# Two transformer layers, MoBA then MLA attention, each with gated feed-forward

A Trainium2 kernel in Tile, and a series of changes to it. Each change is traced through the code, then its result is given.

The kernel keeps the activations feature-major in `xT` and streams every weight matrix through `Stream`: DMAs fill `raw` tiles, ScalarE (VectorE for the very first piece) copies a piece to its high part, and VectorE forms the low part by subtraction. Each quantum in `quanta` consumes one split piece with TensorE products of high and low parts, accumulated in PSUM. Work such as norms, rotations, softmax and evacuation is attached to quantum numbers by `at`, `first` and `first_in`, so it is issued between matmul bursts in a fixed code order. Dependencies on tiles order the engines, and pools with a set number of slots per tag bound how far any stage can run ahead.

## The kernel

This version passes the check below. Parts that the changes do not touch are left out, as marked.

~~~python
import math
from contextlib import ExitStack
import numpy as np
import concourse.bass as bass
import concourse.tile as tile
from concourse import mybir
from concourse._compat import with_exitstack
F32 = mybir.dt.float32
F32R = mybir.dt.float32r
BF16 = mybir.dt.bfloat16
AF = mybir.ActivationFunctionType
ALU = mybir.AluOpType
PSUM = bass.MemoryType.PSUM
P = 128
S = 256
D = 2048
NT = S // P
KD = D // P
H = 16
DFF = 5632
NF = DFF // P
EPS = 1e-6
FAR = 1e30
MOBA_SCALE = 128 ** -0.5
MLA_SCALE = 192 ** -0.5
KVN = 288
C_AN, C_FN, C_GQA, C_GKVA, C_GQN, C_GKN, C_CW = 0, 32, 64, 68, 72, 73, 74
C_CB = C_CW + 6 * NF
C_END = C_CB + 2 * NF
T_MC, T_MS, T_LC, T_LS = 0, 64, 128, 256
T_END = 384
G_Q, G_K, G_QR, G_KR = 0, 32, 64, 128
G_END = 192
AHEAD_UNITS = 6
AHEAD_PIECES = 4
SINGLE_UNITS = 8
WO_OPEN = 8
ROOM = 64
BY_TOKEN, BY_FEATURE = (8, 8), (24, 56)
H_START = 8
H_TILES = 0, 4, 16
class Halves:
    def __init__(self, tiles):
        self.tiles = tiles
    def __getitem__(self, at):
        p, k, s = at
        i = int(k >= H_TILES[1])
        return self.tiles[i][p, k - H_TILES[i], s]
class Stream:
    def __init__(self, nc, raw_pool, part_pool, units, starts):
        self.starts = starts
        self.nc, self.raw_pool, self.part_pool = nc, raw_pool, part_pool
        self.units = units
        self.pieces = [(u, i, n) for u, (_, k, n) in enumerate(units) for i in range(k)]
        self.raw, self.parts = {}, {}
        self.loaded = self.split_to = 0
    def load(self, upto):
        while self.loaded < min(upto, len(self.units)):
            u = self.loaded
            src, k, n = self.units[u]
            t = self.raw_pool.tile([P, 2 * 512], F32, name="raw")
            step = n if u < SINGLE_UNITS else k * n
            for c in range(0, k * n, step):
                self.nc.sync.dma_start(t[:, c : c + step], src[:, c : c + step])
            self.raw[u] = t
            self.loaded += 1
    def begin(self, load_x):
        ends = {1: 3, 3: 5, 5: 8, 8: 12, 11: 16}
        load_x(0, 1)
        at = 1
        for u in range(AHEAD_UNITS):
            src, k, n = self.units[u]
            self.raw[u] = t = self.raw_pool.tile([P, 2 * 512], F32, name="raw")
            for i in range(k):
                queue = self.nc.scalar if u == i == 0 else self.nc.sync
                queue.dma_start(t[:, i * n : (i + 1) * n], src[:, i * n : (i + 1) * n])
                end = ends.get(u * k + i, at)
                if end > at:
                    load_x(at, end)
                    at = end
        self.loaded = AHEAD_UNITS
    def split(self, upto):
        while self.split_to < min(upto, len(self.pieces)):
            i = self.split_to
            u, j, n = self.pieces[i]
            self.load(u + AHEAD_UNITS)
            w = self.raw[u][:, j * n : (j + 1) * n]
            b, c = self.starts(u, j)
            hi = self.part_pool.tile([P, 512 + ROOM], F32R, name="whi")[:, b : b + max(n, 512)]
            lo = self.part_pool.tile([P, 512 + ROOM], F32R, name="wlo")[:, c : c + max(n, 512)]
            if i == 0:
                self.nc.vector.tensor_copy(hi[:, :n], w)
            else:
                self.nc.scalar.copy(hi[:, :n], w)
            self.nc.vector.tensor_tensor(
                lo[:, :n], w, hi[:, :n].bitcast(F32), op=ALU.subtract
            )
            self.parts[i] = (hi, lo, n)
            self.split_to += 1
    def take(self, i):
        return self.parts.pop(i)
@with_exitstack
def trunk(ctx: ExitStack, tc: tile.TileContext, a, out):
    nc = tc.nc
    const = ctx.enter_context(tc.tile_pool(name="const", bufs=1))
    keep = ctx.enter_context(tc.tile_pool(name="keep", bufs=1))
    raw_pool = ctx.enter_context(tc.tile_pool(name="raw", bufs=AHEAD_UNITS))
    part_pool = ctx.enter_context(tc.tile_pool(name="parts", bufs=AHEAD_PIECES + 1))
    small = ctx.enter_context(tc.tile_pool(name="small", bufs=4))
    ps_acc = ctx.enter_context(tc.tile_pool(name="ps_acc", bufs=4, space=PSUM))
    ps_tp = ctx.enter_context(tc.tile_pool(name="ps_tp", bufs=2, space=PSUM))
    ps_sc = ctx.enter_context(tc.tile_pool(name="ps_sc", bufs=2, space=PSUM))
    dram = ctx.enter_context(tc.tile_pool(name="dram", bufs=2, space=bass.MemoryType.DRAM))
    ctx.enter_context(tc.manual_schedule())
    mm = nc.tensor.matmul
    def units_of(name, n=512):
        w = a[name]
        half = w.shape[2] // 2
        return [
            (w[u][:, c : c + half], half // n, n) for u in range(w.shape[0]) for c in (0, half)
        ]
    def grouped(name, per, g):
        return units_of(name)[2 * g * per : 2 * (g + 1) * per]
    units = []
    for g in range(4):
        for name in ("moba_wq", "moba_wk", "moba_wv"):
# ... lines 127 to 133 left out
    for g in range(4):
        names = ("mla_wkn", "mla_wqn", "mla_wv") if g else ("mla_wqn", "mla_wqr", "mla_wkn", "mla_wv")
        for name in names:
            units += grouped(name, 1, 1 if name == "mla_wqr" else g)
    units += units_of("mla_wo")
    units += units_of("ffn_gu1")
    units += units_of("ffn_down1")
    def starts(u, j):
        if units[u][2] > 512:
            return 0, 0
        return BY_TOKEN if u < 96 or 400 <= u < 444 else BY_FEATURE
    assert len(units) == 740
    ws = Stream(nc, raw_pool, part_pool, units, starts)
    att = ExitStack()
    att_pool = att.enter_context(tc.tile_pool(name="att", bufs=2))
    xT = keep.tile([P, KD, S], F32, name="xT")
    par = const.tile([P, C_END], F32, name="par")
    nc.gpsimd.dma_start(par[:, :C_CW], a["par"][:, :C_CW])
    ones = const.tile([P, 1], F32, name="ones")
    nc.gpsimd.memset(ones, 1.0)
    zeros = const.tile([P, 512], BF16, name="zeros")
    nc.vector.memset(zeros, 0.0)
    idle = ps_sc.tile([P, 512], F32, name="sc")
    for _ in range(12):
        mm(idle, zeros[:, :P], zeros, start=True, stop=True)
    ws.begin(lambda j0, j1: nc.sync.dma_start(xT[:, j0:j1, :], a["xT"][:, j0:j1, :]))
    warm = const.tile([P, 1], F32, name="warm")
    nc.scalar.activation(warm, ones, AF.Square)
    tab = const.tile([P, T_END], F32, name="tab")
    gains = const.tile([P, G_END], F32, name="gains")
    gcol = const.tile([P, 2], F32, name="gcol")
    mtab = att_pool.tile([P, 2, 2 * NT, 32], F32, name="mtab", bufs=1)
    def load_taps():
        nc.sync.dma_start(par[:, C_CW:], a["par"][:, C_CW:])
    def load_constants():
        nc.sync.dma_start(tab, a["tab"])
        for off, name in (
            (G_Q, "moba_gq"), (G_K, "moba_gk"), (G_QR, "mla_g_qr"), (G_KR, "mla_g_kr"),
# ... lines 172 to 178 left out
    def load_columns():
        for i, name in enumerate(("moba_gq", "moba_gk")):
            src = a[name]
            nc.sync.dma_start(
                gcol[:, i : i + 1], bass.AP(tensor=src.tensor, offset=src.offset, ap=[[1, P], [1, 1]])
            )
    ident = const.tile([P, P], F32, name="ident")
# ... lines 186 to 190 left out
    mhalf = const.tile([P, 64], F32, name="mhalf")
    nc.gpsimd.memset(mhalf, -0.5)
    mask = const.tile([P, 3 * P], F32, name="mask")
# ... lines 194 to 201 left out
    def at(q, f, *args):
        side.setdefault(q, []).append((f, args))
    def first(q, f, *args):
        ahead.setdefault(q, []).append((f, args))
    def first_in(q, rank, f, *args):
        leading.setdefault(q, [[], []])[rank].append((f, args))
    def add(f, *args):
        quanta.append((f, args))
        return len(quanta) - 1
    def tok_major(state, lhs, kt, k_last, t_hi, t_lo, n):
        if kt == 0:
            state["acc"] = [ps_acc.tile([P, 512], F32, name="acc") for _ in range(NT)]
        src = lhs()
        def product(t, part):
            c = (S if part == 2 else 0) + t * P
            mm(
                state["acc"][t][:, :n], src[:, kt, c : c + P], (t_lo if part == 1 else t_hi)[:, :n],
                start=kt == 0 and part == 0, stop=kt == k_last and part == 2,
            )
# ... lines 221 to 226 left out
    def open_bank(state):
        state["acc"] = ps_acc.tile([P, 512], F32, name="acc")
    def feat_major(state, rhs, k0, k_last, first, t_hi, t_lo, n, half=0):
        if first and half == 0 and "acc" not in state:
            open_bank(state)
        src = rhs()
        o = state["acc"][:, half * S : (half + 1) * S]
        for k in range(n // P):
            kt = k0 + k
            w_hi, w_lo = t_hi[:, k * P : (k + 1) * P], t_lo[:, k * P : (k + 1) * P]
            mm(o, w_hi, src[:, kt, :S], start=first and k == 0, stop=False, skip_group_check=True)
            mm(o, w_hi, src[:, kt, S:], start=False, stop=False, skip_group_check=True)
            mm(o, w_lo, src[:, kt, :S], start=False, stop=kt == k_last, skip_group_check=True)
    class Norm:
        def __init__(self, gain_col, spread):
            self.gain_col, self.spread = gain_col, spread
            self.h, self.sq = None, {}
        def high(self, j):
            if self.h is None:
                tiles = []
                for i in range(2):
                    k = H_TILES[i + 1] - H_TILES[i]
                    t = keep.tile([P, k * 2 * S + 64], F32R, name=f"h{i}")
# ... lines 250 to 253 left out
        def low(self, j):
            g = par[:, self.gain_col + j : self.gain_col + j + 1]
            hi, lo = self.h[:, j, :S], self.h[:, j, S:]
            nc.vector.scalar_tensor_tensor(
                lo, xT[:, j, :], g, hi.bitcast(F32), op0=ALU.mult, op1=ALU.subtract
            )
        def scaled(self, j):
            self.high(j)
            self.low(j)
        def square(self, j):
            if j == 0:
                self.acc = small.tile([P, S], F32, name="nacc", bufs=1)
                nc.scalar.activation(self.acc, xT[:, j, :], AF.Square)
            else:
                self.sq[j] = small.tile([P, S], F32, name="nsq", bufs=3)
                nc.scalar.activation(self.sq[j], xT[:, j, :], AF.Square)
        def total(self, j):
            if j:
                nc.vector.tensor_tensor(self.acc, self.acc, self.sq.pop(j), op=ALU.add)
        def plan(self, q, j):
            at(q, self.high, j)
            at(q, self.square, j)
            at(q + 1, self.low, j)
            at(q + 1, self.total, j)
        def now(self, j):
            self.high(j)
            self.square(j)
            self.low(j)
            self.total(j)
        def sums(self):
            self.rstd = column_rstd(self.acc, 1.0 / D)
        def rows(self):
            self.rstd_b = spread_rows(self.rstd) if self.spread else None
    def column_rstd(acc, inv_n):
        st = ps_tp.tile([P, 512], F32, name="tp")
        for t in range(NT):
            mm(st[:, t : t + 1], acc[:, t * P : (t + 1) * P], ones, start=True, stop=True)
        ms = small.tile([P, NT], F32, name="ms")
        nc.vector.tensor_scalar(ms, st[:, :NT], inv_n, EPS, op0=ALU.mult, op1=ALU.add)
        r = small.tile([P, NT], F32, name="rstd")
        nc.gpsimd.tensor_tensor(r, ms, mhalf[:, :NT], op=ALU.pow)
        return r
    def spread_rows(r):
        pb = ps_tp.tile([P, 512], F32, name="tp")
# ... lines 298 to 301 left out
        rb = small.tile([P, S], F32, name="rstd_b", bufs=1)
        nc.scalar.copy(rb, pb[:, :S])
        return rb
    def residual(state, j, half):
        nc.vector.tensor_tensor(
            xT[:, j, :], xT[:, j, :], state["acc"][:, half * S : (half + 1) * S], op=ALU.add
        )
    def store(j):
        nc.sync.dma_start(out[:, j, :], xT[:, j, :])
    def last_out(state, j, half):
        for t, queue in enumerate((nc.scalar, nc.sync)):
            s = slice(t * P, (t + 1) * P)
            o = half * S + t * P
            nc.vector.tensor_tensor(xT[:, j, s], xT[:, j, s], state["acc"][:, o : o + P], op=ALU.add)
            queue.dma_start(out[:, j, s], xT[:, j, s])
    def cross_out(srcs, b):
        w = b.shape[1] // P
        there = dram.tile([4, 32, 4, w * 32], F32, name=f"there{w}")
        to = b.rearrange("p (j n t c) -> p t n j c", j=4, t=len(srcs), c=32)
        for t, src in enumerate(srcs):
            nc.vector.transpose(to[:, t], src.rearrange("p (n j c) -> p n j c", j=4, c=32))
        for i in range(4):
            nc.sync.dma_start(
                there.rearrange("j a i m -> i a j m")[i],
                b[32 * i : 32 * (i + 1)].rearrange("a (j m) -> a j m", j=4),
            )
        return there
    def cross_in(dst, there):
        nc.sync.dma_start(dst, there.rearrange("j a i m -> (j a) (i m)"))
    class Heads:
        def __init__(self, state, n_heads, dh, gain, rot, tabs, scale, later=False):
            self.state, self.n, self.dh, self.gain, self.later = state, n_heads, dh, gain, later
            self.rot, self.tabs, self.scale = rot, tabs, scale
            self.sq = {}
        def evac(self):
            n, dh = self.n, self.dh
            if dh == P:
                self.x = att_pool.tile([P, NT, n, dh], F32, name="qk", bufs=2)
            else:
                self.x = att_pool.tile([P, NT, n, dh], F32, name="qr", bufs=1)
            self.ss = small.tile([P, NT, n], F32, name="ss")
# ... lines 343 to 349 left out
        def squared(self, t):
            if self.gain is not None:
                if t == 0:
                    self.blk = att_pool.tile([P, NT, 4 * P], F32, name="blk", bufs=1)
                sq = self.blk[:, t]
            else:
                sq = att_pool.tile([P, 16 * 32], F32, name="sq" if self.dh == P else "ro2", bufs=2)
            nc.scalar.activation(sq, self.x[:, t].rearrange("p n d -> p (n d)"), AF.Square)
            self.sq[t] = sq.rearrange("p (n d) -> p n d", n=self.n)
        def sums(self, t):
            nc.vector.tensor_reduce(
                out=self.ss[:, t], in_=self.sq[t], op=ALU.add, axis=mybir.AxisListType.X
            )
        def rstd(self):
            n = self.n
            ms = small.tile([P, NT * n], F32, name="hms")
            def times_scale(engine, x):
                x = x.rearrange("p (t n) -> p t n", n=n)
                r = self.scale()[:, :, None].to_broadcast([P, NT, n])
                engine.tensor_tensor(x, x, r, op=ALU.mult)
# ... lines 370 to 376 left out
            self.r = small.tile([P, NT * n], F32, name="hr")
# ... lines 378 to 380 left out
        def scaled(self, t):
            r = self.r[:, t * self.n : (t + 1) * self.n]
            nc.vector.tensor_tensor(
                self.x[:, t], self.x[:, t], r[:, :, None].to_broadcast([P, self.n, self.dh]),
                op=ALU.mult,
            )
        def rotate(self, t, stages=range(4)):
# ... lines 388 to 395 left out
            def over(s):
                return s[:, None, :].to_broadcast([P, n, s.shape[1]])
            def part(name):
                r = att_pool.tile([P, n * rot], F32, name=name, bufs=2)
                return r.rearrange("p (n r) -> p n r", n=n)
# ... lines 401 to 405 left out
            if 1 in stages:
                nc.vector.tensor_tensor(t2[:, :, :hf], x[:, :, hf:rot], over(st[:, :hf]), op=ALU.mult)
            if 2 in stages:
                nc.vector.tensor_tensor(t2[:, :, hf:], x[:, :, :hf], over(st[:, hf:]), op=ALU.mult)
            if 3 in stages:
                nc.vector.tensor_tensor(x[:, :, :rot], t1, t2, op=ALU.add)
        def cross(self, tag="blk", bufs=1):
            b = att_pool.tile([P, NT * 4 * P], F32, name="blk", tag=tag, bufs=bufs)
            self.there = cross_out([self.x[:, t].rearrange("p n d -> p (n d)") for t in range(NT)], b)
        def crossed(self):
            cross_in(self.x.rearrange("p t n d -> p (t n d)"), self.there)
        def heads_of(self):
            x = self.x.rearrange("p t n d -> p (t n d)")
            return x.rearrange("p (i m c) -> p m i c", i=4, c=32)
        def turned(self, dst, pair, i0):
            tp = ps_tp.tile([P, 512], F32, name="tp")
            flat = self.x.rearrange("p t n d -> p t (n d)")
            for i in range(2):
                for t in range(NT):
                    c = (i0 + i) * P
                    nc.tensor.transpose(
                        tp[:, (i * NT + t) * P : (i * NT + t + 1) * P], flat[:, t, c : c + P], ident
                    )
            pair["tp"] = tp
    def three(o, w_hi, w_lo, m_hi, m_lo, start, stop, **flags):
        mm(o, w_hi, m_hi, start=start, stop=False, **flags)
        mm(o, w_hi, m_lo, start=False, stop=False, **flags)
        mm(o, w_lo, m_hi, start=False, stop=stop, **flags)
    class Head:
        def __init__(self, h, qT, kT, v, i, oT, rope=None, pair=None):
            self.h, self.qT, self.kT, self.v, self.i = h, qT, kT, v, i
            self.oT, self.rope, self.pair = oT, rope, pair
            self.apart = rope is not None and h >= H // 2
        def scores(self):
            sc = ps_sc.tile([P, 512], F32, name="sc")
# ... lines 441 to 460 left out
        def biased(self):
            if self.pair:
                self.s_first, self.s_second = self.pair.scores_of(self.i % 2)
            else:
                self.s = att_pool.tile([P, 3 * P], F32, name="s", bufs=3)
                self.s_first, self.s_second = self.s[:, :P], self.s[:, P:]
            self.st = small.tile([P, 6], F32, name="sst")
# ... lines 468 to 471 left out
            def like(x, out):
                return x.rearrange("p (b s) -> p b s", b=2) if len(out.shape) == 3 else x
# ... lines 474 to 481 left out
        def exps(self):
            for k, x in enumerate((self.s_first, self.s_second)):
                nc.scalar.activation(
                    x, x, AF.Exp, bias=self.st[:, k : k + 1], scale=-1.0,
                    accum_out=self.st[:, 2 + k : 3 + k],
                )
        def normal(self):
            nc.vector.reciprocal(self.st[:, 4:6], self.st[:, 2:4])
            for k, x in enumerate((self.s_first, self.s_second)):
                nc.vector.tensor_scalar(x, x, self.st[:, 4 + k : 5 + k], None, op0=ALU.mult)
        def turn(self):
            tp = ps_tp.tile([P, 512], F32, name="tp")
            for c in range(3):
                nc.tensor.transpose(tp[:, c * P : (c + 1) * P], self.s[:, c * P : (c + 1) * P], ident)
            self.tp = tp
        def turned(self):
            pT = att_pool.tile([P, 2, S], F32R, name="pT", bufs=2)
            self.pT1 = att_pool.tile([P, P], F32, name="pT1", bufs=2)
# ... lines 500 to 503 left out
        def values(self):
            o = ps_sc.tile([P, 512], F32, name="sc")
# ... lines 506 to 513 left out
        def parted(self):
            oT = self.oT()
            hi, lo = oT[:, self.h, :S], oT[:, self.h, S:]
            nc.scalar.copy(hi, self.o[:, :S])
            nc.vector.tensor_tensor(lo, self.o[:, :S], hi.bitcast(F32), op=ALU.subtract)
        def plan(self, q, q_values, q_turn=None):
            q_turn = q_turn or q + 6
            at(q, self.scores)
            at(q, self.biased)
            late = self.rope is not None
            at(q + 1 + (late and q_turn == q + 6), self.exps)
            at(q + 2 + late + (late and q_turn == q + 6), self.normal)
            first_in(q_turn, 1, self.turn)
            first_in(q_turn, 1, self.turned)
            first_in(q_values, 0, self.values)
            first_in(q_values, 0, self.parted)
    class Pair:
        def __init__(self):
            self.s = self.pT = None
        def scores_of(self, t):
            if self.s is None:
                self.s = att_pool.tile([P, 6 * P], F32, name="s", bufs=2)
            blocks = self.s.rearrange("p (b s) -> p b s", b=6)
            return blocks[:, 2 * t], blocks[:, 2 * t + 1 : 5 + t : 3 - t]
        def cross(self):
            b = att_pool.tile([P, 6 * P], F32, name="sblk", bufs=1)
            self.there = cross_out([self.s], b)
        def crossed(self):
            cross_in(self.s, self.there)
        def turned(self):
            src = self.s.rearrange("p (i n c) -> p n i c", i=4, n=6)
            self.pT = att_pool.tile([P, 2, 2, S], F32R, name="pT", bufs=1)
            self.pT1 = att_pool.tile([P, 2, P], F32, name="pT1", bufs=1)
# ... lines 547 to 552 left out
        def turned_of(self, t):
            return (self.pT[:, 0, t], self.pT[:, 1, t]), self.pT1[:, t]
        def plan(self, heads, q, q_values):
            for hd in heads:
                at(q, hd.scores)
                at(q, hd.biased)
            for hd in heads:
                at(q + 1, hd.exps)
            for hd in heads:
                at(q + 2, hd.normal)
            at(q + 3, self.cross)
            at(q + 5, self.crossed)
            first_in(q_values - 2, 1, self.turned)
            for hd in heads:
                first_in(q_values, 0, hd.values)
                first_in(q_values, 0, hd.parted)
    n1 = Norm(C_AN, False)
    env = {}
    def moba_tiles(g):
        if g == 0:
            env["oT"] = att_pool.tile([P, H, 2 * S], F32R, name="oT", bufs=1)
        env["qT", g] = (
            att_pool.tile([P, 4, P], F32, name="q0"), att_pool.tile([P, 2, 4, P], F32R, name="q1"),
        )
        env["kT", g] = (
            att_pool.tile([P, 2, 2, P], F32, name="k0").rearrange("p b i s -> b p i s"),
            att_pool.tile([P, 2, 2, 2, S], F32R, name="k", bufs=1).rearrange("p b k i s -> b p k i s"),
        )
        env["v", g] = (
            att_pool.tile([P, 2, 512], F32R, name="v"), att_pool.tile([P, 512], F32, name="v1"),
        )
    def copied(dst, src, gain):
        if gain is None:
            nc.scalar.copy(dst, src)
        else:
            nc.scalar.activation(dst, src, AF.Copy, scale=gain)
    def rest_of(lo, src, hi, gain):
        if gain is None:
            nc.vector.tensor_tensor(lo, src, hi.bitcast(F32), op=ALU.subtract)
        else:
            nc.vector.scalar_tensor_tensor(
                lo, src, gain, hi.bitcast(F32), op0=ALU.mult, op1=ALU.subtract
            )
    def queries_out(dst, tp, i0, gain=None):
        q0, q1 = dst
        src = tp.rearrange("p (a t s) -> p a t s", a=2, t=NT)
# ... lines 599 to 601 left out
        rest_of(lo, src[:, :, 1], hi, gain)
    def keys_out(dst, tp, i0, gain=None):
        k0, k = dst
        src = tp.rearrange("p (a s) -> p a s", a=2)
# ... lines 606 to 617 left out
    def crossed_keys(dst, hs):
        k0, k = dst
        for b in range(2):
# ... lines 621 to 623 left out
            nc.vector.tensor_tensor(lo, src, hi.bitcast(F32), op=ALU.subtract)
            nc.scalar.copy(k0[b].rearrange("p n (i c) -> p n i c", c=32), src[:, 0::2])
    def evac_parts(state, key, scale):
        v0, v1 = env[key]
        hi, lo = v0[:, 0], v0[:, 1]
        first_, second = (state["acc"][t][:, :512] for t in range(NT))
        if scale is None:
            nc.scalar.copy(hi, first_)
            nc.vector.tensor_tensor(lo, first_, hi.bitcast(F32), op=ALU.subtract)
            nc.scalar.copy(v1, second)
            return
        r = scale()
        nc.scalar.activation(hi, first_, AF.Copy, scale=r[:, 0:1])
        nc.vector.scalar_tensor_tensor(
            lo, first_, r[:, 0:1], hi.bitcast(F32), op0=ALU.mult, op1=ALU.subtract
        )
        nc.scalar.activation(v1, second, AF.Copy, scale=r[:, 1:2])
    def plan_heads(q, hs, key, out, apart, total, rest):
        at(q, hs.evac)
        for t in range(NT):
            at(q + 1 + apart * t, hs.squared, t)
            at(q + total + apart * t, hs.sums, t)
        q += rest
        at(q, hs.rstd)
        for t in range(NT):
            at(q + 2 + 2 * t, hs.scaled, t)
            at(q + 3 + 2 * t, hs.rotate, t)
        at(q + 6, hs.cross)
        at(q + 8, hs.crossed)
        at(q + 17, lambda: out(env[key], hs))
    at(-1, n1.scaled, 0)
    def signed_gains():
        for s, f in (
            (gains[:, G_Q : G_Q + 32], MOBA_SCALE), (gcol[:, :1], MOBA_SCALE), (gains[:, G_QR : G_QR + 64], MLA_SCALE),
# ... lines 658 to 661 left out
        nc.vector.memset(gcol[:32], 1.0)
    def gained_moba(i):
        g = gains[:, 32 * i : 32 * (i + 1)]
        src = tab[:, : 4 * 32].rearrange("p (a r) -> p a r", r=32)
        def over(s):
            return s[:, None, :].to_broadcast([P, NT, s.shape[1]])
        nc.vector.tensor_tensor(mtab[:, i, :NT], src[:, :NT], over(g), op=ALU.mult)
        nc.vector.tensor_tensor(mtab[:, i, NT:, :16], src[:, NT:, :16], over(g[:, 16:]), op=ALU.mult)
        nc.vector.tensor_tensor(mtab[:, i, NT:, 16:], src[:, NT:, 16:], over(g[:, :16]), op=ALU.mult)
    at(9, load_constants)
    at(22, load_columns)
    at(30, signed_gains)
    for i in range(2):
        at(31 + 2 * i, gained_moba, i)
    at(64, load_taps)
    for g in range(4):
        for kind in "qkv":
            state = {"first": g == 0 and kind == "q"}
            for kt in range(KD):
                q = add(tok_major, state, lambda: n1.h, kt, KD - 1)
                if g == 0 and kind == "q" and kt + 1 < KD:
                    first(q + 1, n1.scaled, kt + 1)
                if g == 0 and kind == "k" and kt < 12:
                    for j in range(kt * 4 // 3, (kt + 1) * 4 // 3):
                        at(q, n1.square, j)
                        at(q + 1, n1.total, j)
            if g == 0 and kind == "q":
                at(q + 14, n1.sums)
            if kind == "q":
                at(q, moba_tiles, g)
            if kind == "v":
                at(q, evac_parts, state, ("v", g), lambda: n1.rstd)
                q_v = q
            else:
                i = "qk".index(kind)
                tabs = mtab[:, i].rearrange("p a r -> p (a r)"), 0, NT * 32
                hs = Heads(state, 4, P, kind, 32, tabs, lambda: n1.rstd, later=g == 0)
                plan_heads(q, hs, (("qT", "kT")[i], g), (crossed_queries, crossed_keys)[i],
                           *((0, 2, 3) if g else ((2, 5, 15), (0, 4, 6))[i]))
                q_k = q
        for b in range(2):
            pair = Pair()
            heads = [
                Head(
                    4 * g + i, lambda g=g: env["qT", g], lambda g=g: env["kT", g], lambda g=g: env["v", g],
                    i, lambda: env["oT"], pair=pair,
                )
                for i in (2 * b, 2 * b + 1)
            ]
            q0 = q_k + ((22, 28) if 0 < g < 3 else (22, 25) if g else (25, 29))[b]
            pair.plan(heads, q0, q0 + 14)
    def plan_wo(norm, order):
        states = {}
        seen = set()
        done = {}
        ready = []
        last = None
        for j, kq in order:
            pr = j // 2
            states.setdefault(pr, {})
            fresh = pr not in seen
            seen.add(pr)
            def work(t_hi, t_lo, n, j=j, kq=kq, pr=pr, fresh=fresh):
                if fresh:
                    open_bank(states[pr])
                feat_major(states[pr], lambda: env["oT"], 4 * kq, KD - 1, fresh, t_hi, t_lo, n, j % 2)
            last = add(work)
            done[j] = done.get(j, 0) + 1
            if done[j] == 4 and done.get(j ^ 1, 0) == 4:
                for jj in (j & ~1, j | 1):
                    at(last, residual, states[pr], jj, jj % 2)
                    ready.append((last, jj))
        nxt = 0.0
        for i, (q, jj) in enumerate(ready):
            nxt = max(nxt, q + 1)
            if i < KD - 2:
                norm.plan(int(nxt), jj)
                nxt += 2.5
            else:
                at(int(nxt) - 1, norm.now, jj)
        at(last + 3, norm.sums)
        at(last + 4, norm.rows)
        return last
# ... lines 745 to 747 left out
    def open_ffn(layer):
# ... lines 749 to 753 left out
        ffn["pool"] = ffn["stack"].enter_context(tc.tile_pool(name=f"ffn{layer}", bufs=2))
        ffn["a"] = ffn["pool"].tile([P, NF, 2 * S], F32R, name="a", bufs=1)
        ffn["g"] = [ffn["pool"].tile([P, S + 2], F32, name=f"g{i}", bufs=1) for i in range(2)]
        for g in ffn["g"]:
            nc.vector.memset(g[:, 0:2], 0.0)
    class FTile:
        def __init__(self, layer, j, norm):
            self.layer, self.j, self.norm = layer, j, norm
            self.gate, self.up = {}, {}
        def cw(self, i):
            c = C_CW + (self.layer * 3 + i) * NF + self.j
            return par[:, c : c + 1]
        def evac_gate(self):
            self.g = ffn["g"][self.j % 2]
            nc.vector.tensor_tensor(
                self.g[:, 2:], self.gate["acc"][:, :S], self.norm.rstd_b, op=ALU.mult
            )
        def conv_last(self):
            self.c = ffn["pool"].tile([P, S], F32, name="c")
# ... lines 773 to 776 left out
        def conv_rest(self):
            for i in (1, 0):
                nc.vector.scalar_tensor_tensor(
                    self.c, self.g[:, i : i + S], self.cw(i), self.c, op0=ALU.mult, op1=ALU.add
                )
        def silu(self):
            nc.scalar.activation(self.c, self.c, AF.Silu)
        def scaled(self):
            nc.vector.tensor_tensor(self.c, self.c, self.norm.rstd_b, op=ALU.mult)
        def product(self):
            nc.vector.tensor_tensor(self.c, self.c, self.up["acc"][:, :S], op=ALU.mult)
        def high(self):
            nc.scalar.copy(ffn["a"][:, self.j, :S], self.c)
        def low(self):
            a_ = ffn["a"]
            nc.vector.tensor_tensor(
                a_[:, self.j, S:], self.c, a_[:, self.j, :S].bitcast(F32), op=ALU.subtract
            )
    def plan_gate_up(layer, norm):
        for j in range(NF):
            f = FTile(layer, j, norm)
# ... lines 798 to 813 left out
    plan_gate_up(0, n2)
    n3 = Norm(C_AN + KD, False)
    def plan_down_feat(norm):
        for j in range(KD):
            st = {}
            for kq in range(NF // 4):
                q = add(lambda t_hi, t_lo, n, st=st, kq=kq: feat_major(
                    st, lambda: ffn["a"], 4 * kq, NF - 1, kq == 0, t_hi, t_lo, n))
            if norm is None and j == KD - 1:
                at(q, last_out, st, j, 0)
                return
            at(q, residual, st, j, 0)
            if norm is None:
                at(q, store, j)
            elif j < KD - 1:
                norm.plan(q + 2, j)
            else:
                at(q, norm.now, j)
                at(q + 3, norm.sums)
        return q
    plan_down_feat(n3)
    att2 = ExitStack()
    q_start = len(quanta)
    def open_mla():
        nonlocal att_pool
        ffn["stack"].close()
        att_pool = att2.enter_context(tc.tile_pool(name="att2", bufs=2))
        env["ckv"] = att_pool.tile([P, NT, 2 * KVN], F32, name="ckv", bufs=1)
        env["ckvT"] = att_pool.tile([P, 4, 2 * S], F32R, name="ckvT", bufs=1)
        env["cqT"] = att_pool.tile([P, 4, 2 * S], F32R, name="cqT", bufs=1)
        env["oT"] = att_pool.tile([P, H, 2 * S], F32R, name="oT", bufs=1)
        env["qrT"] = att_pool.tile([P, 8, S], F32R, name="qrT", bufs=1)
    def kva_evac(state, half):
        for t in range(NT):
            nc.scalar.activation(
                env["ckv"][:, t, half * KVN : (half + 1) * KVN], state["acc"][t][:, :KVN],
                AF.Copy, scale=n3.rstd[:, t : t + 1],
            )
    def kva_squares(half):
        if half == 0:
            env["kvss"] = small.tile([P, NT, 3], F32, name="kvss")
        cols = ((0, 0, KVN),) if half == 0 else ((1, KVN, 512), (2, 512, 576))
        for t in range(NT):
            for k, lo, hi in cols:
                junk = att_pool.tile([P, 512], F32, name="kvjunk", tag="ro1", bufs=2)
# ... lines 859 to 863 left out
    def kva_rstd():
        ss = env["kvss"]
        ms = small.tile([P, NT, 2], F32, name="kvms")
# ... lines 867 to 870 left out
        env["kvr"] = small.tile([P, NT * 2], F32, name="kvr")
# ... lines 872 to 874 left out
    def kva_scale():
        for t in range(NT):
            c = env["ckv"][:, t]
            nc.vector.tensor_scalar(
                c[:, :512], c[:, :512], env["kvr"][:, 2 * t : 2 * t + 1], None, op0=ALU.mult
            )
    def kr_rotate(t):
        if t == 0:
            env["krr"] = att_pool.tile([P, NT, 2, 64], F32, name="krr", bufs=1)
# ... lines 884 to 890 left out
        t1 = att_pool.tile([P, 64], F32, name="kro1", bufs=2)
        t2 = att_pool.tile([P, 64], F32, name="kro2", bufs=2)
# ... lines 893 to 897 left out
    def kva_turn(r):
        tp = ps_tp.tile([P, 512], F32, name="tp")
# ... lines 900 to 909 left out
    def kr_turn():
        tp = ps_tp.tile([P, 512], F32, name="tp")
# ... lines 912 to 915 left out
        env["kr"] = att_pool.tile([P, 2, S], F32R, name="kr", tag="ckv", bufs=1)
# ... lines 917 to 920 left out
    def cq_part(state, r):
# ... lines 922 to 926 left out
        if r == 0:
            cq["acc"] = att_pool.tile([P, S], F32, name="cacc", bufs=1)
            nc.scalar.activation(cq["acc"], src, AF.Square)
        else:
            sq = small.tile([P, S], F32, name="nsq", bufs=3)
            nc.scalar.activation(sq, src, AF.Square)
            nc.vector.tensor_tensor(cq["acc"], cq["acc"], sq, op=ALU.add)
    def cq_sums():
        st = ps_tp.tile([P, 512], F32, name="tp")
        for t in range(NT):
            mm(st[:, t : t + 1], cq["acc"][:, t * P : (t + 1) * P], ones, start=True, stop=True)
        ms = small.tile([P, NT], F32, name="cms")
# ... lines 939 to 943 left out
        f = small.tile([P, NT], F32, name="cf")
        nc.gpsimd.tensor_tensor(f, ms, mhalf[:, :NT], op=ALU.pow)
        cq["scale"] = small.tile([P, NT], F32, name="cscale", bufs=1)
# ... lines 947 to 956 left out
    def gained_tables():
        gt = env["gtab"] = att_pool.tile([P, 2 * NT, 64], F32, name="gtab", bufs=1)
        g = gains[:, G_QR : G_QR + 64]
        def over(s):
            return s[:, None, :].to_broadcast([P, NT, s.shape[1]])
# ... lines 962 to 966 left out
    at(q_start + 10, gained_tables)
    at(q_start + 26, lambda: nc.scalar.activation(warm, ones, AF.Exp))
    class Rotary:
        def __init__(self, pair, i0):
            self.pair, self.i0 = pair, i0
        def out(self, i):
            heads = env["qrT"][:, 4 * i + self.i0 : 4 * i + self.i0 + 2]
            tp = self.pair["tp"].rearrange("p (a s) -> p a s", a=2)
            rows, rest = (slice(k * 64, (k + 1) * 64) for k in (i, 1 - i))
            nc.scalar.copy(heads[rows], tp[rows])
            nc.vector.tensor_tensor(heads[rest], tp[rows], heads[rows].bitcast(F32), op=ALU.subtract)
    def rotary_crossed(hs, i, t):
        src = hs.x.rearrange("p t n d -> p (t n d)").rearrange("p (i n t c) -> p t n i c", i=4, n=4, t=NT)
        heads = env["qrT"][:, 4 * i : 4 * i + 4, t * P : (t + 1) * P].rearrange("p n (i c) -> p n i c", c=32)
        rows, rest = (slice(k * 64, (k + 1) * 64) for k in (i, 1 - i))
        nc.scalar.copy(heads[rows], src[rows, t])
        nc.vector.tensor_tensor(heads[rest], src[rows, t], heads[rows].bitcast(F32), op=ALU.subtract)
    def rotary_queries(u, steps, crossing=False):
        state = {}
        for kt in range(4):
            q = add(tok_major, state, lambda: env["cqT"], kt, 3)
        hs = Heads(state, 8, 64, None, 64, None, lambda: cq["scale"])
        steps = iter(q + n for n in steps)
        def rotate(t, stage):
            hs.tabs = (env["gtab"].rearrange("p a r -> p (a r)"), 0, NT * 64)
            hs.rotate(t, (stage,))
        at(q, hs.evac)
        for t in range(NT):
            at(q + (2 + t) * u, hs.squared, t)
        for t in range(NT):
            at(next(steps), hs.sums, t)
        at(next(steps), hs.rstd)
        for t in range(NT):
            at(next(steps), hs.scaled, t)
        for t in range(NT):
            for stage in range(4):
                at(next(steps), rotate, t, stage)
        if crossing:
            at(next(steps), hs.cross, "qk", 2)
            at(next(steps), hs.crossed)
            for i in range(2):
                for t in range(NT):
                    at(next(steps), rotary_crossed, hs, i, t)
            return
        for i0 in (0, 2):
            pair = {}
            n = next(steps)
            at(n, lambda p=pair, i0=i0: hs.turned(None, p, i0))
            parts = Rotary(pair, i0)
            at(n, parts.out, 0)
            at(n + 1, parts.out, 1)
    rotary_queries(0, (1, 2, 2, 4, 5, 6, 7, 7, 8, 9, 11, 11, 12, 12, 14, 20, 21, 22, 23), True)
    def two_tiles(state, kt, t_hi, t_lo, n):
        for i in range(2):
            c = slice(i * KVN, (i + 1) * KVN)
            tok_major(state, lambda: n3.h, kt + i, KD - 1, t_hi[:, c], t_lo[:, c], KVN)
    for half in range(2):
        state = {}
        for kt in range(0, KD, 2):
            q = add(two_tiles, state, kt)
        at(q, kva_evac, state, half)
        at(q + (0 if half else 2), kva_squares, half)
    def open_room():
        for name, i, dt in (("room", 0, F32), ("rparts", 1, F32R)):
            k = H_TILES[i + 1] - H_TILES[i]
            t = keep.tile([P, k * 2 * S + 64], dt, name=name, tag=f"h{i}")
            env[name] = t[:, H_START : H_START + k * 2 * S].rearrange("p (k s) -> p k s", k=k)
# ... lines 1034 to 1041 left out
    def mla_tiles(g):
# ... lines 1043 to 1050 left out
        if g == 1:
            env["k0b"] = att_pool.tile([P, 2, P], F32, name="k0b", tag="krr", bufs=1)
# ... lines 1053 to 1057 left out
    def with_gain(out, c):
        return lambda dst, tp, i0: out(dst, tp, i0, par[:, c : c + 1])
    def plan_latent(q, hs, key, out, squares, sums, rest, scaled, turns):
        at(q, hs.evac)
        for t in range(NT):
# ... lines 1063 to 1070 left out
    for g in range(4):
        for kind in "kqv" if g else "qrkv":
# ... lines 1073 to 1082 left out
            else:
                q_q = q
                hs = Heads(state, 4, P, None, 0, None, (lambda: cq["scale"]) if kind == "q" else None)
                c, put = (C_GQN, queries_out) if kind == "q" else (C_GKN, keys_out)
                steps = {
                    "q": ((0, 1), (1, 3), 3, (5, 7), (9, 10)), "k": ((0, 0), (1, 2), 2, (5, 7), (10, 11)),
                }[kind]
                if g == 0:
                    steps = {
                        "q": ((1, 1), (3, 4), 5, (8, 9), (11, 12)), "k": ((1, 1), (3, 4), 4, (6, 7), (9, 10)),
                    }[kind]
                plan_latent(q, hs, ("qT" if kind == "q" else "kT", g), with_gain(put, c), *steps)
        for i in range(4):
            hd = Head(
                4 * g + i, lambda g=g: env["qT", g], lambda g=g: env["kT", g], lambda g=g: env["v", g],
                i, lambda: env["oT"],
                rope=lambda h=4 * (i % 2) + 2 * (g % 2) + i // 2: (env["qrT"][:, h], env["kr"]),
            )
            q0 = q_q + 11 + 3 * i
            last = g == i == 3
            hd.plan(q0, q0 + (7 if last else 8 if i == 3 else 9), q0 + 5 if last else None)
    n4 = Norm(C_FN + KD, True)
    plan_wo(n4, WO_ORDER2)
    plan_gate_up(1, n4)
# ... lines 1107 to 1109 left out
    for f, args in side.pop(-1):
        f(*args)
    for q, (f, args) in enumerate(quanta):
        for g, gargs in ahead.pop(q, []):
            g(*gargs)
# ... lines 1115 to 1133 left out
WO_ORDER = WO_ORDER2 = wo_order(WO_OPEN)
def _units(pieces, per=4):
    n = pieces.shape[0]
    return np.ascontiguousarray(
        pieces.reshape(n // per, per, P, -1).transpose(0, 2, 1, 3).reshape(n // per, P, -1)
    )
def _by_token(w, n=512):
    k, m = w.shape
    return _units(w.reshape(k // P, P, m // n, n).transpose(2, 0, 1, 3).reshape(-1, P, n))
def _feature_pieces(w):
    k, m = w.shape
    return w.reshape(k // 512, 4, P, m // P, P).transpose(3, 0, 2, 1, 4).reshape(m // P, k // 512, P, 512)
def _by_feature(w, order=None):
    p = _feature_pieces(w)
    if order is not None:
        p = np.stack([p[j, kq] for j, kq in order])
    return _units(p.reshape(-1, P, 512))
def _columns(v):
    return v.reshape(-1, P).T
# ... lines 1153 to 1191 left out
def kernel(**inputs):
# ... lines 1193 to 1196 left out
    for name, v in _layout(inputs).items():
        v = np.ascontiguousarray(v)
        arrays[f"in_{name}"] = v
        aps[name] = nc.dram_tensor(
            f"in_{name}", v.shape, mybir.dt.from_np(v.dtype), kind="ExternalInput"
        ).ap()
    out = nc.dram_tensor("out_0", (P, KD, S), F32, kind="ExternalOutput").ap()
# ... lines 1204 to 1208 left out
~~~

## The check

Each version is built for the chip and then run in the instruction-level simulator with its race detector on. The run must end, and the outputs must be finite and agree with the reference within bounds. A version can fail by a data race (a PSUM bank conflict among them), a semaphore race, a deadlock, NaN or inf, wrong values, a read of memory that it has not written, or a refusal by the build. The simulator fills memory that was never written with NaN and refuses most reads of bytes that still belong to an earlier tile. Tile gives a tile its slot at its first write; tiles of one tag take their slots in the order in which the code first writes them, while other ready work may be reordered; a deadlock over slots is found when the kernel is built.

## Change 1, to the kernel above

~~~diff
--- before.py
+++ after.py
@@ -409,8 +409,8 @@
                 nc.vector.tensor_tensor(t2[:, :, hf:], x[:, :, :hf], over(st[:, hf:]), op=ALU.mult)
             if 3 in stages:
                 nc.vector.tensor_tensor(x[:, :, :rot], t1, t2, op=ALU.add)
-        def cross(self, tag="blk", bufs=1):
-            b = att_pool.tile([P, NT * 4 * P], F32, name="blk", tag=tag, bufs=bufs)
+        def cross(self):
+            b = att_pool.tile([P, NT * 4 * P], F32, name="blk", bufs=1)
             self.there = cross_out([self.x[:, t].rearrange("p n d -> p (n d)") for t in range(NT)], b)
         def crossed(self):
             cross_in(self.x.rearrange("p t n d -> p (t n d)"), self.there)
@@ -970,18 +970,12 @@
         def __init__(self, pair, i0):
             self.pair, self.i0 = pair, i0
         def out(self, i):
-            heads = env["qrT"][:, 4 * i + self.i0 : 4 * i + self.i0 + 2]
+            heads = env["qrT"][:, 4 * (self.i0 // 2) + 2 * i : 4 * (self.i0 // 2) + 2 * i + 2]
             tp = self.pair["tp"].rearrange("p (a s) -> p a s", a=2)
             rows, rest = (slice(k * 64, (k + 1) * 64) for k in (i, 1 - i))
             nc.scalar.copy(heads[rows], tp[rows])
             nc.vector.tensor_tensor(heads[rest], tp[rows], heads[rows].bitcast(F32), op=ALU.subtract)
-    def rotary_crossed(hs, i, t):
-        src = hs.x.rearrange("p t n d -> p (t n d)").rearrange("p (i n t c) -> p t n i c", i=4, n=4, t=NT)
-        heads = env["qrT"][:, 4 * i : 4 * i + 4, t * P : (t + 1) * P].rearrange("p n (i c) -> p n i c", c=32)
-        rows, rest = (slice(k * 64, (k + 1) * 64) for k in (i, 1 - i))
-        nc.scalar.copy(heads[rows], src[rows, t])
-        nc.vector.tensor_tensor(heads[rest], src[rows, t], heads[rows].bitcast(F32), op=ALU.subtract)
-    def rotary_queries(u, steps, crossing=False):
+    def rotary_queries(u, steps):
         state = {}
         for kt in range(4):
             q = add(tok_major, state, lambda: env["cqT"], kt, 3)
@@ -1001,13 +995,6 @@
         for t in range(NT):
             for stage in range(4):
                 at(next(steps), rotate, t, stage)
-        if crossing:
-            at(next(steps), hs.cross, "qk", 2)
-            at(next(steps), hs.crossed)
-            for i in range(2):
-                for t in range(NT):
-                    at(next(steps), rotary_crossed, hs, i, t)
-            return
         for i0 in (0, 2):
             pair = {}
             n = next(steps)
@@ -1015,7 +1002,7 @@
             parts = Rotary(pair, i0)
             at(n, parts.out, 0)
             at(n + 1, parts.out, 1)
-    rotary_queries(0, (1, 2, 2, 4, 5, 6, 7, 7, 8, 9, 11, 11, 12, 12, 14, 20, 21, 22, 23), True)
+    rotary_queries(0, (1, 2, 2, 4, 5, 6, 7, 7, 8, 9, 11, 11, 12, 13, 15))
     def two_tiles(state, kt, t_hi, t_lo, n):
         for i in range(2):
             c = slice(i * KVN, (i + 1) * KVN)
@@ -1096,7 +1083,7 @@
             hd = Head(
                 4 * g + i, lambda g=g: env["qT", g], lambda g=g: env["kT", g], lambda g=g: env["v", g],
                 i, lambda: env["oT"],
-                rope=lambda h=4 * (i % 2) + 2 * (g % 2) + i // 2: (env["qrT"][:, h], env["kr"]),
+                rope=lambda h=4 * (g % 2) + 2 * (i % 2) + i // 2: (env["qrT"][:, h], env["kr"]),
             )
             q0 = q_q + 11 + 3 * i
             last = g == i == 3
~~~

The change drops the DRAM crossing for the first group of rotary queries, turns them with `hs.turned` like the second group, and renumbers the head slots of `qrT`. Two things are to be checked: whether the slot that `Rotary.out` writes for each head is the one its `rope` lambda reads, and whether the fifteen steps give each transpose a fully rotated `hs.x` and a free `tp` slot.

Transpose block `i0 + a` carries two rotary heads of 64 rows, and `out(i)` reads row half `i`, which is head `2 * (i0 + a) + i` of the eight. It writes that head to slot `4 * (i0 // 2) + 2 * i + a`. In the `rope` lambda, head `4 * (g % 2) + i` has `i0 // 2` equal to `g % 2`, `a` equal to `i // 2` and row half `i % 2`. Its index `4 * (g % 2) + 2 * (i % 2) + i // 2` is therefore the written slot for all eight heads.

The branch draws two `sums`, one `rstd`, two `scaled`, eight `rotate` and two transpose steps, which makes fifteen. The last `rotate` stage stands at `q + 12`. `hs.turned` reads `hs.x` at `q + 13` and `q + 15`, later in code order, so its transposes wait for the rotation's final add.

The first `tp` tile is read at `q + 13` and `q + 14`, before the second is written at `q + 15`. `ps_tp` has two slots, and these two tiles need only one at a time.

Verdict: it passes the check.

Result: the version passed the check.

## Change 2, on top of change 1

~~~diff
--- before.py
+++ after.py
@@ -31,8 +31,9 @@
 T_END = 384
 G_Q, G_K, G_QR, G_KR = 0, 32, 64, 128
 G_END = 192
-AHEAD_UNITS = 6
+AHEAD_UNITS = 5
 AHEAD_PIECES = 4
+PAIRS = 3
 SINGLE_UNITS = 8
 WO_OPEN = 8
 ROOM = 64
@@ -65,7 +66,7 @@
             self.raw[u] = t
             self.loaded += 1
     def begin(self, load_x):
-        ends = {1: 3, 3: 5, 5: 8, 8: 12, 11: 16}
+        ends = {1: 3, 3: 5, 5: 8, 8: 12, 9: 16}
         load_x(0, 1)
         at = 1
         for u in range(AHEAD_UNITS):
@@ -84,19 +85,23 @@
             i = self.split_to
             u, j, n = self.pieces[i]
             self.load(u + AHEAD_UNITS)
-            w = self.raw[u][:, j * n : (j + 1) * n]
-            b, c = self.starts(u, j)
-            hi = self.part_pool.tile([P, 512 + ROOM], F32R, name="whi")[:, b : b + max(n, 512)]
-            lo = self.part_pool.tile([P, 512 + ROOM], F32R, name="wlo")[:, c : c + max(n, 512)]
+            if i % 2 == 0:
+                self.pair = [
+                    self.part_pool.tile([P, 2, 512 + ROOM], F32R, name=name) for name in ("whi", "wlo")
+                ]
+            k = self.units[u][1] - j if u >= SINGLE_UNITS else 1
+            w = self.raw[u][:, j * n : (j + k) * n].rearrange("p (k n) -> p k n", k=k)
+            hi, lo = (
+                tile[:, i % 2 : i % 2 + k, at : at + n] for tile, at in zip(self.pair, self.starts(u, j))
+            )
             if i == 0:
-                self.nc.vector.tensor_copy(hi[:, :n], w)
+                self.nc.vector.tensor_copy(hi, w)
             else:
-                self.nc.scalar.copy(hi[:, :n], w)
-            self.nc.vector.tensor_tensor(
-                lo[:, :n], w, hi[:, :n].bitcast(F32), op=ALU.subtract
-            )
-            self.parts[i] = (hi, lo, n)
-            self.split_to += 1
+                self.nc.scalar.copy(hi, w)
+            self.nc.vector.tensor_tensor(lo, w, hi.bitcast(F32), op=ALU.subtract)
+            for m in range(k):
+                self.parts[i + m] = (hi[:, m], lo[:, m], n)
+            self.split_to += k
     def take(self, i):
         return self.parts.pop(i)
 @with_exitstack
@@ -105,7 +110,7 @@
     const = ctx.enter_context(tc.tile_pool(name="const", bufs=1))
     keep = ctx.enter_context(tc.tile_pool(name="keep", bufs=1))
     raw_pool = ctx.enter_context(tc.tile_pool(name="raw", bufs=AHEAD_UNITS))
-    part_pool = ctx.enter_context(tc.tile_pool(name="parts", bufs=AHEAD_PIECES + 1))
+    part_pool = ctx.enter_context(tc.tile_pool(name="parts", bufs=PAIRS))
     small = ctx.enter_context(tc.tile_pool(name="small", bufs=4))
     ps_acc = ctx.enter_context(tc.tile_pool(name="ps_acc", bufs=4, space=PSUM))
     ps_tp = ctx.enter_context(tc.tile_pool(name="ps_tp", bufs=2, space=PSUM))
@@ -638,11 +643,11 @@
             lo, first_, r[:, 0:1], hi.bitcast(F32), op0=ALU.mult, op1=ALU.subtract
         )
         nc.scalar.activation(v1, second, AF.Copy, scale=r[:, 1:2])
-    def plan_heads(q, hs, key, out, apart, total, rest):
+    def plan_heads(q, hs, key, out, total, rest):
         at(q, hs.evac)
         for t in range(NT):
-            at(q + 1 + apart * t, hs.squared, t)
-            at(q + total + apart * t, hs.sums, t)
+            at(q + 1, hs.squared, t)
+            at(q + total, hs.sums, t)
         q += rest
         at(q, hs.rstd)
         for t in range(NT):
@@ -670,9 +675,9 @@
         nc.vector.tensor_tensor(mtab[:, i, NT:, 16:], src[:, NT:, 16:], over(g[:, :16]), op=ALU.mult)
     at(9, load_constants)
     at(22, load_columns)
-    at(30, signed_gains)
+    at(26, signed_gains)
     for i in range(2):
-        at(31 + 2 * i, gained_moba, i)
+        at(27 + i, gained_moba, i)
     at(64, load_taps)
     for g in range(4):
         for kind in "qkv":
@@ -697,7 +702,7 @@
                 tabs = mtab[:, i].rearrange("p a r -> p (a r)"), 0, NT * 32
                 hs = Heads(state, 4, P, kind, 32, tabs, lambda: n1.rstd, later=g == 0)
                 plan_heads(q, hs, (("qT", "kT")[i], g), (crossed_queries, crossed_keys)[i],
-                           *((0, 2, 3) if g else ((2, 5, 15), (0, 4, 6))[i]))
+                           *((2, 3) if g else ((2, 15), (4, 6))[i]))
                 q_k = q
         for b in range(2):
             pair = Pair()
@@ -708,7 +713,7 @@
                 )
                 for i in (2 * b, 2 * b + 1)
             ]
-            q0 = q_k + ((22, 28) if 0 < g < 3 else (22, 25) if g else (25, 29))[b]
+            q0 = q_k + ((22, 28) if 0 < g < 3 else (22, 25) if g else (25, 31))[b]
             pair.plan(heads, q0, q0 + 14)
     def plan_wo(norm, order):
         states = {}
@@ -819,9 +824,6 @@
             for kq in range(NF // 4):
                 q = add(lambda t_hi, t_lo, n, st=st, kq=kq: feat_major(
                     st, lambda: ffn["a"], 4 * kq, NF - 1, kq == 0, t_hi, t_lo, n))
-            if norm is None and j == KD - 1:
-                at(q, last_out, st, j, 0)
-                return
             at(q, residual, st, j, 0)
             if norm is None:
                 at(q, store, j)
~~~

The change splits weight pieces into two-piece `whi` and `wlo` tiles, loads five units ahead, retimes the first group's steps, and stores the last output column through `residual` and `store`. Two things are to be checked: whether `PAIRS` slots hold every piece split but not yet multiplied, and whether `i % 2` and `k` place each piece in its own half of `self.pair`, single-piece units included.

In the version it starts from, each tag has `AHEAD_PIECES + 1` = 5 one-piece slots, so its `split` calls, which the diff leaves alone, keep at most pieces `q` to `q + 4` open. For even `q` these lie in pairs `q/2` to `q/2 + 2`, and for odd `q` in pairs `(q - 1)/2` to `(q + 3)/2`. That is three pairs either way. Splitting a unit's second piece early only fills a half of a pair already counted, so `PAIRS = 3` holds them.

Below unit 8, `k` is 1: the even piece makes `self.pair` and takes half 0, and the odd piece takes half 1. `_units` packs four 512-column pieces, so a half is two pieces. Only the 576-column pieces of `two_tiles` stand alone, since a `raw` tile has 1024 columns. Two loops of eight quanta consume sixteen of them, an even number, so every two-piece unit starts at an even index and fills both halves. Start 0 with 576 columns, or start 56 with 512, stays within `512 + ROOM` = 576. `begin` now visits indices 0 to 9, and key 9 of `ends` brings columns 12 to 15. In group 0, `gained_moba` at 27 and 28 precedes the first `rotate` at 33, and the second pair writes `pT` at 74, after the first pair's read at 70.

Verdict: it passes the check.

Result: the version passed the check.

## Change 3, on top of change 1

~~~diff
--- before.py
+++ after.py
@@ -31,8 +31,9 @@
 T_END = 384
 G_Q, G_K, G_QR, G_KR = 0, 32, 64, 128
 G_END = 192
-AHEAD_UNITS = 6
+AHEAD_UNITS = 5
 AHEAD_PIECES = 4
+PAIRS = 3
 SINGLE_UNITS = 8
 WO_OPEN = 8
 ROOM = 64
~~~

The change lowers `AHEAD_UNITS` from 6 to 5 and adds a constant `PAIRS`. Two things are to be checked: whether the `raw` slots suffice for the units that `load(u + AHEAD_UNITS)` keeps in flight, and whether the piece indices that `begin` visits reach every key of `ends`, so that all sixteen columns of `xT` are loaded.

While unit `u` is being split, `load(u + AHEAD_UNITS)` stops at `loaded` = `u + 5`, so units `u` to `u + 4` are in flight. `raw_pool` takes `bufs=AHEAD_UNITS`, also 5. The slot that unit `u + 4` needs belonged to unit `u - 1`, whose splits stand earlier in the code. The `raw` slots suffice.

`begin` loops over `range(AHEAD_UNITS)`, five units of two pieces, so `u * k + i` runs from 0 to 9. `load_x(0, 1)` brings column 0. Keys 1, 3, 5 and 8 of `ends` then bring columns 1–2, 3–4, 5–7 and 8–11. The remaining key is 11, which only a sixth unit would visit, so `at` stops at 12 and `begin` issues no load for columns 12 to 15.

`first(q + 1, n1.scaled, kt + 1)` reaches `kt + 1` = 12 within the first sixteen quanta. `scaled` calls `high` and `low`, and `low` passes `xT[:, j, :]` with `j` = 12 to `scalar_tensor_tensor`. Those bytes of `xT` were never written.

Verdict: it reads memory that it has not written, or goes out of bounds.

Result: the version read memory that it had not written, or went out of bounds.

~~~text
RuntimeError: Attempt to read data for sbuf tensor xT_86 (id: 6) accessed memory that's uninitialized
~~~

## Change 4, to the kernel above

~~~diff
--- before.py
+++ after.py
@@ -1015,7 +1015,7 @@
             parts = Rotary(pair, i0)
             at(n, parts.out, 0)
             at(n + 1, parts.out, 1)
-    rotary_queries(0, (1, 2, 2, 4, 5, 6, 7, 7, 8, 9, 11, 11, 12, 12, 14, 20, 21, 22, 23), True)
+    rotary_queries(0, (1, 2, 2, 4, 5, 6, 7, 7, 8, 9, 11, 11, 12, 13, 15))
     def two_tiles(state, kt, t_hi, t_lo, n):
         for i in range(2):
             c = slice(i * KVN, (i + 1) * KVN)
@@ -1096,7 +1096,7 @@
             hd = Head(
                 4 * g + i, lambda g=g: env["qT", g], lambda g=g: env["kT", g], lambda g=g: env["v", g],
                 i, lambda: env["oT"],
-                rope=lambda h=4 * (i % 2) + 2 * (g % 2) + i // 2: (env["qrT"][:, h], env["kr"]),
+                rope=lambda h=4 * (g % 2) + 2 * (i % 2) + i // 2: (env["qrT"][:, h], env["kr"]),
             )
             q0 = q_q + 11 + 3 * i
             last = g == i == 3
~~~

The change gives the first `rotary_queries` call fifteen steps without crossing, so it takes the transpose branch, and renumbers the `qrT` slot in the `rope` lambda. Two things are to be checked: whether the fifteen steps match the `next(steps)` calls of that branch, in order, and whether the slot that `Rotary.out` writes for a head equals the slot that `rope` reads.

The call passes fifteen entries and leaves `crossing` at `False`. The branch draws two for `sums`, one for `rstd`, two for `scaled` and eight for `rotate`, ending at 12, then 13 and 15 for the two values of `i0`. Count and order fit, and each transpose follows the last rotation.

`Rotary.out` is untouched: row half `i` of block `i0 + a`, which is head `2 * (i0 + a) + i`, goes to slot `4 * i + i0 + a`. The lambda now reads `4 * (g % 2) + 2 * (i % 2) + i // 2`. Take `g` = 0, `i` = 1. Head 1 is half 1 of block 0 and was written to slot 4, but slot 2 is read. Slot 2 received half 0 of block 2, which is head 4.

Head 3 is written to 5 and read from 3, head 4 to 2 and from 4, head 6 to 3 and from 5. Heads 0, 2, 5 and 7 agree. Every slot is written and in bounds, so nothing is refused. Four heads of eight score another head's rotary query against `env["kr"]`, and their softmax weights come out wrong.

Verdict: it gives wrong values.

Result: the version gave wrong values.

~~~text
output 0 (1, 256, 2048): relative error 4.152e-01 (under 2e-2 is asked for); farthest at (0, 138, 1356): -5.780475616455078 for 20.88382339477539
~~~

## Change 5, on top of change 2

~~~diff
--- before.py
+++ after.py
@@ -156,7 +156,7 @@
     nc.gpsimd.dma_start(par[:, :C_CW], a["par"][:, :C_CW])
     ones = const.tile([P, 1], F32, name="ones")
     nc.gpsimd.memset(ones, 1.0)
-    zeros = const.tile([P, 512], BF16, name="zeros")
+    zeros = att_pool.tile([P, 512], BF16, name="zeros", tag="pT1", bufs=1)
     nc.vector.memset(zeros, 0.0)
     idle = ps_sc.tile([P, 512], F32, name="sc")
     for _ in range(12):
@@ -313,12 +313,6 @@
         )
     def store(j):
         nc.sync.dma_start(out[:, j, :], xT[:, j, :])
-    def last_out(state, j, half):
-        for t, queue in enumerate((nc.scalar, nc.sync)):
-            s = slice(t * P, (t + 1) * P)
-            o = half * S + t * P
-            nc.vector.tensor_tensor(xT[:, j, s], xT[:, j, s], state["acc"][:, o : o + P], op=ALU.add)
-            queue.dma_start(out[:, j, s], xT[:, j, s])
     def cross_out(srcs, b):
         w = b.shape[1] // P
         there = dram.tile([4, 32, 4, w * 32], F32, name=f"there{w}")
~~~

The change allocates `zeros` from `att_pool` under the tag `pT1` instead of from `const`, and deletes the function `last_out`. Two things are to be checked: whether every read of `zeros` comes before `Pair.turned` first writes `pT1` in that one slot, and whether no remaining plan refers to `last_out`.

`zeros` is `[P, 512]` in BF16, 1024 bytes a partition, and `pT1` in `Pair.turned` is `[P, 2, P]` in F32, also 1024, each with `bufs=1`. The memset and the twelve `mm(idle, zeros[:, :P], zeros, start=True, stop=True)` stand ahead of every quantum. For `g` = 0, the `q` and `k` quanta end at 15 and 31, so the first pair has `q0` = 31 + 25 = 56, values at 70 and `turned` at 68. Its first write of `pT1` waits for the release of `zeros` after the twelfth matmul, and those matmuls wait for nothing that `pT1` produces. The `pT1` of `Head.turned`, with two slots, belongs to the MLA heads, which are issued after `open_mla` rebinds `att_pool` to `att2`.

In the version it starts from, `plan_down_feat` registers `at(q, residual, st, j, 0)` for each `j` and, when `norm is None`, `at(q, store, j)`. Both functions stay defined, and the last column takes this path too. Deleting `last_out` removes no instruction from the plan.

Verdict: it passes the check.

Result: the version passed the check.

## Change 6, on top of change 1

~~~diff
--- before.py
+++ after.py
@@ -31,8 +31,9 @@
 T_END = 384
 G_Q, G_K, G_QR, G_KR = 0, 32, 64, 128
 G_END = 192
-AHEAD_UNITS = 6
+AHEAD_UNITS = 5
 AHEAD_PIECES = 4
+PAIRS = 3
 SINGLE_UNITS = 8
 WO_OPEN = 8
 ROOM = 64
@@ -65,7 +66,7 @@
             self.raw[u] = t
             self.loaded += 1
     def begin(self, load_x):
-        ends = {1: 3, 3: 5, 5: 8, 8: 12, 11: 16}
+        ends = {1: 3, 3: 5, 5: 8, 8: 12, 9: 16}
         load_x(0, 1)
         at = 1
         for u in range(AHEAD_UNITS):
@@ -151,7 +152,7 @@
     nc.gpsimd.dma_start(par[:, :C_CW], a["par"][:, :C_CW])
     ones = const.tile([P, 1], F32, name="ones")
     nc.gpsimd.memset(ones, 1.0)
-    zeros = const.tile([P, 512], BF16, name="zeros")
+    zeros = att_pool.tile([P, 512], BF16, name="zeros", tag="pT1", bufs=1)
     nc.vector.memset(zeros, 0.0)
     idle = ps_sc.tile([P, 512], F32, name="sc")
     for _ in range(12):
@@ -308,12 +309,6 @@
         )
     def store(j):
         nc.sync.dma_start(out[:, j, :], xT[:, j, :])
-    def last_out(state, j, half):
-        for t, queue in enumerate((nc.scalar, nc.sync)):
-            s = slice(t * P, (t + 1) * P)
-            o = half * S + t * P
-            nc.vector.tensor_tensor(xT[:, j, s], xT[:, j, s], state["acc"][:, o : o + P], op=ALU.add)
-            queue.dma_start(out[:, j, s], xT[:, j, s])
     def cross_out(srcs, b):
         w = b.shape[1] // P
         there = dram.tile([4, 32, 4, w * 32], F32, name=f"there{w}")
@@ -638,11 +633,11 @@
             lo, first_, r[:, 0:1], hi.bitcast(F32), op0=ALU.mult, op1=ALU.subtract
         )
         nc.scalar.activation(v1, second, AF.Copy, scale=r[:, 1:2])
-    def plan_heads(q, hs, key, out, apart, total, rest):
+    def plan_heads(q, hs, key, out, total, rest):
         at(q, hs.evac)
         for t in range(NT):
-            at(q + 1 + apart * t, hs.squared, t)
-            at(q + total + apart * t, hs.sums, t)
+            at(q + 1, hs.squared, t)
+            at(q + total, hs.sums, t)
         q += rest
         at(q, hs.rstd)
         for t in range(NT):
@@ -670,9 +665,9 @@
         nc.vector.tensor_tensor(mtab[:, i, NT:, 16:], src[:, NT:, 16:], over(g[:, :16]), op=ALU.mult)
     at(9, load_constants)
     at(22, load_columns)
-    at(30, signed_gains)
+    at(26, signed_gains)
     for i in range(2):
-        at(31 + 2 * i, gained_moba, i)
+        at(27 + i, gained_moba, i)
     at(64, load_taps)
     for g in range(4):
         for kind in "qkv":
@@ -697,7 +692,7 @@
                 tabs = mtab[:, i].rearrange("p a r -> p (a r)"), 0, NT * 32
                 hs = Heads(state, 4, P, kind, 32, tabs, lambda: n1.rstd, later=g == 0)
                 plan_heads(q, hs, (("qT", "kT")[i], g), (crossed_queries, crossed_keys)[i],
-                           *((0, 2, 3) if g else ((2, 5, 15), (0, 4, 6))[i]))
+                           *((2, 3) if g else ((2, 15), (4, 6))[i]))
                 q_k = q
         for b in range(2):
             pair = Pair()
@@ -708,7 +703,7 @@
                 )
                 for i in (2 * b, 2 * b + 1)
             ]
-            q0 = q_k + ((22, 28) if 0 < g < 3 else (22, 25) if g else (25, 29))[b]
+            q0 = q_k + ((22, 28) if 0 < g < 3 else (22, 25) if g else (25, 31))[b]
             pair.plan(heads, q0, q0 + 14)
     def plan_wo(norm, order):
         states = {}
@@ -819,9 +814,6 @@
             for kq in range(NF // 4):
                 q = add(lambda t_hi, t_lo, n, st=st, kq=kq: feat_major(
                     st, lambda: ffn["a"], 4 * kq, NF - 1, kq == 0, t_hi, t_lo, n))
-            if norm is None and j == KD - 1:
-                at(q, last_out, st, j, 0)
-                return
             at(q, residual, st, j, 0)
             if norm is None:
                 at(q, store, j)
~~~

The change loads five units ahead with `ends` adjusted, puts `zeros` under the `pT1` tag of `att_pool`, retimes the first group's steps, and replaces `last_out` by `residual` and `store`. Two things are to be checked: whether all reads of `zeros` precede the first write of `pT1` in their shared slot, and whether `begin` still loads every column of `xT` within its ten pieces.

The matmuls that read `zeros` are the twelve of `for _ in range(12)`, issued after its memset and ahead of quantum 0. `Pair.turned` is planned at `q_values - 2`. In group 0, `q_k` is 31, the first `q0` is 56, `q_values` is 70, so `pT1` is first written at quantum 68. Both tiles take 1024 bytes a partition in the one slot of `att`. For its slot the write waits on matmuls far ahead of it, so the slot passes over without a circle.

`begin` visits five units of two pieces, indices 0 to 9. Keys 1, 3, 5, 8 and 9 move `at` through 3, 5, 8, 12 and 16, so all sixteen columns of `xT` are loaded. `load(u + AHEAD_UNITS)` keeps units `u` to `u + 4` in flight, which is the five slots of `raw`.

The gain tables follow their loads at 9 and 22, with `signed_gains` at 26 and `gained_moba` at 27 and 28. The first `rotate` that uses them stands at 15 + 15 + 3 = 33. The second pair writes `pT` at 74, after the first pair's read at 70. In the last column, `at` appends `residual` before `store`, and the store's DMA waits for the add that writes `xT[:, j, :]`.

Verdict: it passes the check.

Result: the version passed the check.

## Change 7, to the kernel above

~~~diff
--- before.py
+++ after.py
@@ -1015,7 +1015,7 @@
             parts = Rotary(pair, i0)
             at(n, parts.out, 0)
             at(n + 1, parts.out, 1)
-    rotary_queries(0, (1, 2, 2, 4, 5, 6, 7, 7, 8, 9, 11, 11, 12, 12, 14, 20, 21, 22, 23), True)
+    rotary_queries(0, (1, 2, 2, 4, 5, 6, 7, 7, 8, 9, 11, 11, 12, 13, 15, 20, 21, 22, 23), True)
     def two_tiles(state, kt, t_hi, t_lo, n):
         for i in range(2):
             c = slice(i * KVN, (i + 1) * KVN)
~~~

The change moves `hs.cross` and `hs.crossed` of the first rotary queries one quantum later and leaves the four `rotary_crossed` steps in place. Two things are to be checked: whether `crossed` has been issued before `rotary_crossed` reads `hs.x`, and whether the `qk` slot that `cross` takes is free of tiles still to be read at its new step.

The thirteen entries up to 12 serve `sums`, `rstd`, `scaled` and `rotate`. `hs.cross` then stands at `q + 13`, `hs.crossed` at `q + 15`, and the four `rotary_crossed` at `q + 20` to `q + 23`. `crossed` is one DMA that reads `there` and writes all of `hs.x`. The Trainium skill, in "DMA: Bandwidth & Descriptors", says that sharing a queue does not order two DMAs and that a completion semaphore does. The dependencies on `there` and `hs.x` supply those waits, because the writer is issued before the reader at each link. `rotary_crossed` therefore reads the crossed data.

`cross` allocates its block under tag `qk` with two slots, in the pool that `open_mla` opens as `att2`. The other writer of that tag is `evac` with `dh == P`. The MLA heads of that size are planned in the loop over `g`, whose quanta follow the two loops of eight around `two_tiles`, so they lie beyond `q + 16`. At `q + 13` the block is the first `qk` tile of this pool, both slots are unused, and no unread tile is displaced.

Verdict: it passes the check.

Result: the version passed the check.

## Change 8, on top of change 1

~~~diff
--- before.py
+++ after.py
@@ -708,7 +708,7 @@
                 )
                 for i in (2 * b, 2 * b + 1)
             ]
-            q0 = q_k + ((22, 28) if 0 < g < 3 else (22, 25) if g else (25, 29))[b]
+            q0 = q_k + ((22, 28) if 0 < g < 3 else (22, 25) if g else (25, 31))[b]
             pair.plan(heads, q0, q0 + 14)
     def plan_wo(norm, order):
         states = {}
@@ -819,9 +819,6 @@
             for kq in range(NF // 4):
                 q = add(lambda t_hi, t_lo, n, st=st, kq=kq: feat_major(
                     st, lambda: ffn["a"], 4 * kq, NF - 1, kq == 0, t_hi, t_lo, n))
-            if norm is None and j == KD - 1:
-                at(q, last_out, st, j, 0)
-                return
             at(q, residual, st, j, 0)
             if norm is None:
                 at(q, store, j)
~~~

The change starts the second pair of the first group two quanta later and writes the last output column with `residual` and `store` instead of `last_out`. Two things are to be checked: whether the later pair still reads `qT`, `kT` and `v` of its own group before their slots are reused, and whether the final `store` follows the `residual` that completes `xT[:, j, :]`.

Group 0 occupies quanta 0 to 47, sixteen each for `q`, `k` and `v`, so `q_k` is 31 and the second pair now has `q0` = 62. Its `scores` stand at 62 and its `values` at 76. Group 1 ends its `q` quanta at 63, `k` at 79 and `v` at 95. `moba_tiles` at 63 only names tiles, and a slot changes hands at the first write. `plan_heads` puts `out` at `q + 3 + 17`, which is 83 for the queries and 99 for the keys, the single-slot `k` tile included. `evac_parts` writes `v` at 95. Reads at 62 and 76 come before these writes. The single `pT` slot also fits, since the first pair reads it at 70 and the second writes it at 74.

With the early return gone, `j` = 15 runs `at(q, residual, st, j, 0)` and then, as `norm is None`, `at(q, store, j)`. Both land in one list in that order. `residual` has VectorE write all 256 columns of `xT[:, j, :]`, and `store` reads the same columns by DMA, so the tracked dependency holds the DMA until the add has completed.

Verdict: it passes the check.

Result: the version passed the check.
